# A change to a kernel

A Trainium2 kernel in raw Bass. Each change is traced through the code before it is run; then its result is given, and at the end why.

## The inputs

From the reference program:

~~~python
D_MODEL = 1024
BATCH = 1
SEQ = 512
DEPTH = 2
A_HEAD_DIM = 64
A_Q_HEADS = 8
A_KV_HEADS = 2
WINDOW = 128
ROPE_THETA = 10000.0
B_HEADS = 4
B_HEAD_DIM = 128
B_CONV = 4
B_CHUNK = 64
LRU_WIDTH = D_MODEL
LRU_BLOCKS = 4
LRU_CONV = 4
LRU_C = 8.0
D_FF = 4 * D_MODEL
A_Q_W = A_Q_HEADS * A_HEAD_DIM
A_KV_W = A_KV_HEADS * A_HEAD_DIM
B_W = B_HEADS * B_HEAD_DIM
HYB_SPLITS = (A_Q_W, A_KV_W, A_KV_W, 3 * B_W, B_W, B_HEADS, B_HEADS)
HYB_PROJ = A_Q_W + 2 * A_KV_W + 4 * B_W + 2 * B_HEADS
MIX_W = A_Q_W + B_W
N_HYB = (DEPTH + 1) // 2
N_REC = DEPTH // 2
DN_ALPHA = (2 * DEPTH) ** 0.25
DN_BETA = (8 * DEPTH) ** -0.25
LN_EPS = 1e-5
NORM_EPS = 1e-6
HEAD_DIM = 64
A_GROUPS = ((128, 1), (512, 4), (2048, 16))
A_HEADS_PER_GROUP = 4
A_HEADS = A_HEADS_PER_GROUP * len(A_GROUPS)
A_WIDTH = A_HEADS * HEAD_DIM
B_HEADS_2 = D_MODEL // HEAD_DIM
B_WIDTH = B_HEADS_2 * HEAD_DIM
N_A = DEPTH // 2
N_B = DEPTH - N_A
D_FF_2 = 2816
CONV_W = 3
ROPE_DIM = HEAD_DIM // 4
BLK = 128
def setup_inputs(seed=0):
    out = dict(first_inputs(seed))
    for name, value in second_inputs(seed + 1).items():
        if name != "x":
            out[name + "_2"] = value
    return out
def setup_inputs(seed=0):
    import zlib
    import numpy as np
    out = dict(_drawn_inputs(seed))
    spreads = {}
    factors = {'hyb_sinks': 26.336,
     'hyb_a_log': 3.104,
     'hyb_norm_w': 23.337,
     'rec_b_a': 51.386,
     'rec_b_x': 8.0,
     'conv_b_2': 4.932}
    for name, (base, spread) in spreads.items():
        noise = np.random.default_rng([zlib.crc32(name.encode()), seed]).standard_normal(out[name].shape)
        drawn = base * np.exp(spread * noise) if base else spread * noise
        out[name] = __import__('jax').numpy.asarray(drawn.astype(out[name].dtype))
    for name, factor in factors.items():
        out[name] = (out[name] * factor).astype(out[name].dtype)
    return out
~~~

## The kernel

This version passes the check below. Parts that the changes do not touch are left out, as marked.

~~~python
import numpy as np
import concourse.bass as bass
from concourse import mybir
from contextlib import ExitStack
F = mybir.dt.float32
R = mybir.dt.float32r
B16 = mybir.dt.bfloat16
ACT = mybir.ActivationFunctionType
ALU = mybir.AluOpType
AXX = mybir.AxisListType.X
T = 512
ALPHA = 4 ** 0.25
NRAW, NW = 3, 4
VEC_SIZES = [
# ... lines 15 to 17 left out
    ("bf", 1), ("fcw", 264), ("fcb", 88),
# ... lines 19 to 25 left out
SMALL = ["ident", "onesd", "ones", "rot1", "rot2", "causal"]
C0 = [("cos", 512), ("sin", 512), ("mi", 128), ("ms", 128), ("lv", 896), ("sel", 512), ("slide", 256)]
C2 = [("cos", 512), ("sin", 512), ("dil1", 256), ("dil3", 128), ("sel2", 256)]
def places(parts):
    at, out = 0, {}
    for name, k in parts:
        out[name] = (at, k)
# ... lines 33 to 38 stand in the diff
        out = []
        for q in range(4):
            out += [(f"w1_{l}", q * 8 + m, 8) for m in range(8)]
            out += [(f"w2_{l}", q * 8 + m, 8) for m in range(8)]
        return out
    def ffn(l):
        out = []
        for q, n in enumerate((8, 8, 6)):
            out += [(f"up_{l}", 2 * (q * 8 + i) + s, 8) for i in range(n) for s in range(2)]
            out += [(f"dn{n}_{l}", (q * 8 if n == 8 else 0) + m, n) for m in range(8)]
        return out
    plan += mlp(0)
    plan += [("rin", i, 8) for i in range(8)] + [("rwg", i, 8) for i in range(4)]
    plan += [("rin", i, 8) for i in range(8, 16)]
    plan += [("rwo", i, 8) for i in range(8)]
# ... lines 54 to 60 stand in the diff
class Signal:
    def __init__(self, sem):
        self.sem, self.n, self.value = sem, 0, {}
    def at(self, key, by=1):
        self.n += by
        self.value[key] = self.n
        return self.sem, by
class Lane:
    def __init__(self, e):
        self.e, self.met = e, {}
    def wait_ge(self, signal, key):
        if self.e is COUNT:
            return
        value = signal.value[key]
        if self.met.get(signal, 0) < value:
            self.met[signal] = value
            self.e.wait_ge(signal.sem, value)
class Count:
    def then_inc(self, sem, by):
        return self
# ... lines 81 to 86 left out
def build_program(nc, D):
    with ExitStack() as ctx:
        def sb(name, shape, dt=F):
            return ctx.enter_context(nc.sbuf_tensor(name, shape, dt))
        signals = []
        def signal(name):
            signals.append(Signal(ctx.enter_context(nc.semaphore("s_" + name))))
            return signals[-1]
# ... lines 95 to 97 left out
        X = sb("X", [128, 8, T])
        with nc.sbuf_tensor("XH", [128, 8, T], R) as XH, nc.sbuf_tensor("XL", [128, 8, T], R) as XL:
            pass
        XF = sb("XF", [128, 16, T])
        Y = sb("Y", [128, 8, T])
        TM = sb("TM", [128, 8, T])
        VEC = sb("VEC", [128, NVEC])
        CST = sb("CST", [128, len(SMALL) * 128])
        COL = sb("COL", [128, 256])
        identb = sb("IDB", [128, 128], B16)[:, :]
        causal = sb("CSL", [128, 128], B16)[:, :]
        with nc.sbuf_tensor("H", [128, 32, T], R) as H:
            pass
        AR = sb("AR", [128, 32, T])
        PS = [ctx.enter_context(nc.psum_tensor(f"ps{i}", [128, T], F)) for i in range(8)]
        cst = {n: CST[:, 128 * i:128 * i + 128] for i, n in enumerate(SMALL)}
        ident, ones, onesd = cst["ident"], cst["ones"], cst["onesd"]
        EPS5, EPS6 = COL[:, 254:255], COL[:, 255:256]
        S1, S2, RS = TM[:, 0, :], TM[:, 1, :], TM[:, 2, :]
        XHS, XLS = [XH[:, k, :] for k in range(8)], [XL[:, k, :] for k in range(8)]
        Yf = Y[:, :, :].rearrange("p a b -> p (a b)")
        ARf = AR[:, :, :].rearrange("p a b -> p (a b)")
        at0, n0 = places(C0)
        at2, n2 = places(C2)
        def vec(name, i=0, n=1, lo=0, hi=128):
            a = VEC_AT[name] + i
            return VEC[lo:hi, a:a + n]
        def c_of(base, at, name, lo=0, hi=128):
            a, k = at[name]
            return base[lo:hi, a:a + k]
        def c0(name, lo=0, hi=128):
            return c_of(Yf, at0, name, lo, hi)
        def c2(name, lo=0, hi=128):
            return c_of(ARf[:, 18 * T:], at2, name, lo, hi)
        def f32(ap):
            return ap.bitcast(F)
        def sl(i):
            return AR[:, i, :]
        def run(steps, n=None):
            while n is None or n > 0:
                if next(steps, "end") == "end":
                    break
                n = None if n is None else n - 1
        PLAN = plan_units()
        UNIT = {}
        for u, (name, at, kb) in enumerate(PLAN):
# ... lines 144 to 153 left out
        w_hi, w_lo, unit_done = signal("w_hi"), signal("w_lo"), signal("unit")
        def load_weights(sp, g):
# ... lines 156 to 162 left out
            if g >= NRAW:
                _, _, _, _, before, m = GROUPS[g - NRAW]
                sp.wait_ge(w_lo, before + m - 1)
            sp.e.dma_start(dst, src).then_inc(*raw[g % NRAW].at(g, 16))
        def split_hi(act, upto):
            for u in range(act.units, min(upto, len(PLAN))):
                (g, k), n, s = GROUP_OF[u], PLAN[u][2] * 128, u % NW
                if u == 0:
                    act.wait_ge(raw_first, 0)
                else:
                    act.wait_ge(raw[g % NRAW], g)
                if u >= NW:
                    act.wait_ge(unit_done, u - NW)
                act.e.activation(WH[:, s, 0:n], RAW[:, g % NRAW, k, 0:n], ACT.Copy).then_inc(*w_hi.at(u))
            act.units = max(act.units, min(upto, len(PLAN)))
        def split_lo(dve, upto):
            for u in range(dve.units, min(upto, len(PLAN))):
                (g, k), n, s = GROUP_OF[u], PLAN[u][2] * 128, u % NW
                dve.wait_ge(w_hi, u)
                dve.e.tensor_tensor(WL[:, s, 0:n], RAW[:, g % NRAW, k, 0:n], f32(WH[:, s, 0:n]),
                                    ALU.subtract).then_inc(*w_lo.at(u))
            dve.units = max(dve.units, min(upto, len(PLAN)))
        def split_for(split, lane, us, i, beside=0):
            if i == 0 and beside:
                split(lane, us[0] + NW)
            split(lane, us[i] + NW + (1 if i < beside else 0))
        def claim(pe, b):
            for taken, key in pe.until.pop(b, []):
                pe.wait_ge(taken, key)
# ... lines 192 to 197 left out
        def unit(pe, u, b, xh, xl, ready, fill=None):
            kb = PLAN[u][2]
            claim(pe, b)
            pe.wait_ge(w_lo, u)
            for k in range(kb):
                pe.wait_ge(*ready[k])
                mm = three(pe, PS[b][:, :], u, k, xh[k], xl[k], k == 0, k == kb - 1)
                if k == kb - 1:
                    mm.then_inc(*unit_done.at(u))
                if fill:
                    fill(k)
        def beside(pe, us, banks, xh, xl, ready):
            kb = PLAN[us[0]][2]
            for k in range(kb):
                for u, b in zip(us, banks):
                    if k == 0:
                        claim(pe, b)
                        pe.wait_ge(w_lo, u)
                    pe.wait_ge(*ready[k])
                    mm = three(pe, PS[b][:, :], u, k, xh[k], xl[k], k == 0, k == kb - 1)
                    if k == kb - 1:
                        mm.then_inc(*unit_done.at(u))
                    if (k, u) != (kb - 1, us[-1]):
                        yield
        def unit_tok(pe, us, banks, ready, strided, fill=None):
# ... lines 223 to 229 left out
            for t in range(4):
                c = w * (t % (4 // n))
                out = PS[banks[t * n // 4]][:, c:c + w]
                for k in range(8):
# ... lines 234 to 238 left out
                    mm = pe.e.matmul(out, XL[:, k, tk], wh, start=False, stop=False)
                    if n == 2 and t == 3 and k == 7:
                        mm.then_inc(*unit_done.at(us[0]))
                    mm = pe.e.matmul(out, XH[:, k, tk], wl, start=False, stop=k == 7)
                    if t == 3 and k == 7:
                        mm.then_inc(*unit_done.at(us[-1]))
                    if fill and k % 2:
                        fill(4 * t + k // 2)
        def busy(pe, n):
            for _ in range(n):
                pe.e.matmul(PS[7][:, 0:128], ident, ident, start=True, stop=True)
        def ready_of(stage, n=8):
            return [(x_lo, (stage, k)) for k in range(n)]
        x_in = [signal(f"x_in{m}") for m in range(8)]
        c_vec, c_cst, c_c0, c_c2 = signal("c_vec"), signal("c_cst"), signal("c_c0"), signal("c_c2")
        eps_set, const_b = signal("eps"), signal("const_b")
        x_hi, x_lo, x_mix, x_norm = signal("x_hi"), signal("x_lo"), signal("x_mix"), signal("x_norm")
        ev_act, ev_dve, act_own, dve_own = signal("ev_act"), signal("ev_dve"), signal("act_own"), signal("dve_own")
        st_sq, st_s2, st_s1, st_s1d, st_sum = [signal("st_" + n) for n in ("sq", "s2", "s1", "s1d", "sum")]
        st_m2, st_var, st_r = signal("st_m2"), signal("st_var"), signal("st_r")
        ln_c, ln_p, rs_sq, rs_sum = signal("ln_c"), signal("ln_p"), signal("rs_sq"), signal("rs_sum")
        gate_act, gate_dve, gate_pool = signal("gate_act"), signal("gate_dve"), signal("gate_pool")
        cv_act, cv_dve = signal("cv_act"), signal("cv_dve")
        rp_in, rp_rot, rp_sin, rp_cos, rp_out = [signal("rp_" + n) for n in ("in", "rot", "sin", "cos", "out")]
        nm_sq, nm_sum, nm_ln, nm_rs, nm_out = [signal("nm_" + n) for n in ("sq", "sum", "ln", "rs", "out")]
        at_s, at_mx, at_m, at_x, at_r, at_n = [signal("at_" + n) for n in ("s", "mx", "m", "x", "r", "n")]
        at_t, at_e, at_o, at_out = [signal("at_" + n) for n in ("t", "e", "o", "out")]
        d_pe, d_act = [signal(f"d_pe{h}") for h in range(4)], [signal(f"d_act{h}") for h in range(4)]
        d_dve, d_pool = [signal(f"d_dve{h}") for h in range(4)], [signal(f"d_pool{h}") for h in range(4)]
        pe_own, pool_own = signal("pe_own"), signal("pool_own")
        fox_in, out_done = signal("fox_in"), signal("out_done")
        def tables(act):
            act.e.preload_act_table_set("natural_log_exp_and_others")
        def stat_act(act, n, m, y, ready):
            act.wait_ge(*ready)
            if m == 0:
                if n:
                    act.wait_ge(st_r, n - 1)
                act.e.activation(S2, y, ACT.Square).then_inc(*st_sq.at((n, 0)))
# ... lines 278 to 280 left out
            act.e.activation(TM[:, 6 + m % 2, :], y, ACT.Square).then_inc(*st_sq.at((n, m)))
        def stat_dve(dve, n, m, y, mean):
            if m:
# ... lines 284 to 286 left out
                dve.e.tensor_tensor(S2, S2, TM[:, 6 + m % 2, :], ALU.add).then_inc(*st_s2.at((n, m)))
            if mean and m == 7:
                dve.wait_ge(st_s1, (n, 6))
                dve.e.tensor_tensor(S1, S1, y, ALU.add).then_inc(*st_s1d.at(n))
        def stat_pool(pool, n, m, y, ready):
            if m == 7:
                return
            pool.wait_ge(*ready)
# ... lines 295 to 331 left out
        LN = [("ln1", 0, ("hwo",), "mlp0"), ("ln2", 0, ("mlp", 0, 3), "rin"),
# ... lines 333 to 344 left out
        def layer_norm_dve(dve, n):
            _, _, mix, stage = LN[n]
            stats_end_dve(dve, n)
            for i in range(10):
# ... lines 349 to 354 left out
                if 0 <= m and n < 3:
                    dve.wait_ge(x_norm, (n, m))
                    dve.e.tensor_tensor(XL[:, m, :], X[:, m, :], f32(XH[:, m, :]), ALU.subtract).then_inc(*x_lo.at((stage, m)))
        def layer_norm_pool(pool, n):
            for i in range(8):
                t = TM[:, 3 + i % 3, :]
                pool.wait_ge(ln_c, (n, i))
                pool.wait_ge(st_r, n)
                pool.e.tensor_tensor(t, t, RS, ALU.mult).then_inc(*ln_p.at((n, i)))
        def layer_norm_act(act, n):
            name, l, _, stage = LN[n]
            stats_end_act(act, n, True)
            for m in range(8):
                t = TM[:, 3 + m % 3, :]
                g, b = vec(name + "g", 8 * l + m), vec(name + "b", 8 * l + m)
                act.wait_ge(ln_p, (n, m))
                if n < 3:
                    act.wait_ge(unit_done, UNIT[READ_BEFORE[stage]][-1])
                    act.e.activation(XH[:, m, :], t, ACT.Identity, bias=b, scale=g).then_inc(*x_hi.at((stage, m)))
                act.e.activation(X[:, m, :], t, ACT.Identity, bias=b, scale=g).then_inc(*x_norm.at((n, m)))
                if n == 3:
                    act.wait_ge(x_norm, (n, m))
                    if m > 1:
                        act.wait_ge(rs_sum, ("ln", m - 2))
                    act.e.activation(TM[:, 6 + m % 2, :], X[:, m, :], ACT.Square).then_inc(*rs_sq.at(("ln", m)))
            if n == 3:
# ... lines 381 to 387 stand in the diff
                    if i > 2:
                        dve.wait_ge(x_lo, (stage, i - 3))
                    dve.wait_ge(st_r, r)
                    dve.wait_ge(*X_FROM[stage][i])
                    dve.e.scalar_tensor_tensor(TM[:, 3 + i % 3, :], X[:, i, :], vec(gname, gi + i), RS,
                                               ALU.mult, ALU.mult).then_inc(*ln_c.at((stage, i)))
                m = i - 2
                if 0 <= m:
                    dve.wait_ge(x_hi, (stage, m))
                    dve.e.tensor_tensor(XL[:, m, :], TM[:, 3 + m % 3, :], f32(XH[:, m, :]),
                                        ALU.subtract).then_inc(*x_lo.at((stage, m)))
        def rms_apply_act(act, stage):
            for m in range(8):
                act.wait_ge(unit_done, UNIT[LAST_OF_XH[stage]][-1])
                act.wait_ge(ln_c, (stage, m))
                act.e.activation(XH[:, m, :], TM[:, 3 + m % 3, :], ACT.Copy).then_inc(*x_hi.at((stage, m)))
        def rms_add_dve(dve, n, gi, on_pool, each=None):
            for i in range(10):
                if i < 8:
                    t = TM[:, 3 + i % 3, :]
                    dve.wait_ge(st_r, n)
                    if i > 2:
                        dve.wait_ge(*X_ADDED[n][i - 3])
                    dve.e.scalar_tensor_tensor(t, Y[:, i, :], vec("ng", gi + i), RS, ALU.mult, ALU.mult).then_inc(*ln_c.at((n, "y", i)))
                    if i not in on_pool:
                        dve.wait_ge(ln_c, (n, "y", i))
                        dve.e.tensor_tensor(X[:, i, :], X[:, i, :], t, ALU.add).then_inc(*x_mix.at((("add", n), i)))
                if each and i > 1:
                    each(i - 2)
        def rms_add_pool(pool, n, on_pool):
            for i in on_pool:
                pool.wait_ge(ln_c, (n, "y", i))
# ... lines 420 to 426 stand in the diff
                pe.wait_ge(rs_sq, (n, m))
                pe.e.matmul(PS[6][:, :], onesd, TM[:, 6 + m % 2, :], start=m == 0, stop=m == 7).then_inc(*rs_sum.at((n, m)))
            busy(pe, 12)
            pe.until[6] = [(st_r, (n, "x"))]
        def rms_squares_act(act, n, m):
            act.wait_ge(*X_ADDED[n][m])
            if m > 1:
                act.wait_ge(rs_sum, (n, m - 2))
            act.e.activation(TM[:, 6 + m % 2, :], X[:, m, :], ACT.Square).then_inc(*rs_sq.at((n, m)))
        def rms_end_act(act, n):
            act.wait_ge(rs_sum, (n, 7))
            act.wait_ge(ln_c, (n, "y", 7))
            rstd_act(act, RS, PS[6][:, :], 1.0, EPS6, ("rstd", n, "x")).then_inc(*st_r.at((n, "x")))
        def rms_add_on_pe(pe, n, stage):
            steps = beside(pe, UNIT[stage][:3], (0, 1, 2), XHS, XLS, ready_of(stage))
            claim(pe, 6)
            for m in range(8):
                run(steps, 3 if m < 7 else None)
                pe.wait_ge(rs_sq, (n, m))
                pe.e.matmul(PS[6][:, :], onesd, TM[:, 6 + m % 2, :], start=m == 0, stop=m == 7).then_inc(*rs_sum.at((n, m)))
# ... lines 447 to 503 left out
        def softplus_act(act, own, out, x, tmp, ready):
            u, w, l, d = tmp
            act.wait_ge(*ready)
            act.e.activation(u, x, ACT.Abs).then_inc(*gate_act.at((own, "abs")))
            yield
            act.wait_ge(gate_act, (own, "abs"))
            act.e.activation(u, u, ACT.Exp, scale=-1.0).then_inc(*gate_act.at((own, "exp")))
            yield
            yield
            act.wait_ge(gate_dve, (own, "w"))
            act.e.activation(l, w, ACT.Ln).then_inc(*gate_act.at((own, "ln")))
            yield
            for _ in range(6):
                yield
        def softplus_dve(dve, own, out, x, tmp):
# ... lines 519 to 555 left out
        def rope_act(act, key, u, b, dst, scale, view=lambda bank: bank):
# ... lines 557 to 567 left out
        class Attention:
            def __init__(self, tag, jobs, sbanks, tbanks, lse=False):
                self.tag, self.jobs, self.sbanks, self.tbanks, self.lse = tag, jobs, sbanks, tbanks, lse
            def scores(self, i):
                return PS[self.sbanks[i % len(self.sbanks)]][:, 0:self.jobs[i]["nk"]]
            def turned(self, i):
                return PS[self.tbanks[i % len(self.tbanks)]]
        def acol(i, k):
            return COL[:, 8 * (i % 3) + k:8 * (i % 3) + k + 1]
        def attention_pe(pe, a, out_free):
            tag, jobs, ns, nt = a.tag, a.jobs, len(a.sbanks), len(a.tbanks)
            n = len(jobs)
            def scores(i):
                j = jobs[i]
                nk, w = j["nk"], j["mask"].shape[1]
# ... lines 583 to 590 left out
            for i in range(n + 3):
                t = i - 2
                if 0 <= t < n:
# ... lines 594 to 599 left out
                    for x in range(nb):
                        mm = pe.e.transpose(a.turned(t)[:, 128 * x:128 * x + 128], TM[:, t % 3, 128 * x:128 * x + 128], ident)
# ... lines 602 to 645 left out
        def attention_act(act, a, then):
            tag, jobs, n = a.tag, a.jobs, len(a.jobs)
            for i in range(n + 3):
                t = i - 2
                if 0 <= t < n:
                    nk = jobs[t]["nk"]
                    if t > 1:
                        act.wait_ge(at_o, (tag, t - 2))
                    act.wait_ge(at_t, (tag, t))
                    act.e.activation(TM[:, 3 + t % 2, 0:nk], a.turned(t)[:, 0:nk], ACT.Copy).then_inc(*at_e.at((tag, t)))
                if i < n:
                    j = jobs[i]
                    if i > 2:
                        act.wait_ge(at_t, (tag, i - 3))
                    act.wait_ge(at_m, (tag, i))
                    exp = act.e.activation(TM[:, i % 3, 0:j["nk"]], a.scores(i), ACT.Exp, bias=acol(i, 0), accum_out=acol(i, 1))
                    if "sink" in j:
                        exp = act.e.activation(acol(i, 2), j["sink"], ACT.Exp, bias=acol(i, 0))
                    exp.then_inc(*at_x.at((tag, i)))
                if 0 <= i - 3 < n:
                    then(i - 3)
                yield
        def mix_out_pe(pe, name, n, nk, banks, ahead=None):
# ... lines 669 to 901 left out
        AHEAD_BANKS = {"hwo": (4, 5, 6), "woa": (4, 5, 6), "wob": (3, 4, 5)}
        QKV, Z, QA = [sl(i) for i in range(12)], [sl(12 + i) for i in range(4)], [sl(16 + i) for i in range(4)]
        KA, VA, GR, BR = sl(20), sl(21), sl(22), sl(23)
# ... lines 905 to 1230 left out
            dve.e.tensor_tensor(c_, P, e_, ALU.mult).then_inc(*did.at("at"))
# ... lines 1232 to 1253 left out
                dve.e.tensor_tensor(f_, f_, P, ALU.subtract).then_inc(*did.at(("T", lv)))
# ... lines 1255 to 1325 left out
            def out_free(i):
                j = window_jobs[i]["j"]
                if j:
                    pe.wait_ge(x_lo, ("hwo", j - 1))
                else:
                    claim(pe, 7)
# ... lines 1332 to 1343 left out
            def then(i):
                j = window_jobs[i]["j"]
                if i % 8 == 7:
                    act.wait_ge(at_o, ("win", i))
                    act.e.activation(XH[:, j, :], PS[7][:, :], ACT.Copy).then_inc(*x_hi.at(("hwo", j)))
# ... lines 1349 to 1351 left out
            def then(i):
                j = window_jobs[i]["j"]
                if i % 8 == 7:
                    dve.wait_ge(x_hi, ("hwo", j))
                    dve.e.tensor_tensor(XL[:, j, :], PS[7][:, :], f32(XH[:, j, :]), ALU.subtract).then_inc(*x_lo.at(("hwo", j)))
# ... lines 1357 to 1526 left out
        DQ, DK, DV = [sl(i) for i in range(6)], [sl(6 + i) for i in range(6)], [sl(12 + i) for i in range(6)]
        LC, NM = COL[:, 32:80], COL[:, 80:128]
# ... lines 1529 to 1540 left out
        QKV_UNITS = qkv_units()
# ... lines 1542 to 1549 left out
        DIL = [(0, (0, 1)), (0, (2, 3)), (1, (0, 1)), (1, (2, 3))] + [(jb, (0, 1, 2, 3)) for jb in range(2, 6)]
# ... lines 1551 to 1571 left out
        def dil_col(base, d, hp, n, count=1):
# ... lines 1573 to 1700 left out
        def v_pair_act(act, dst, us, banks):
            act.wait_ge(unit_done, us[1])
            if us[0] % NW > us[1] % NW:
                dst = dst[::-1]
            for i, b in enumerate(banks):
                src = PS[b][:, :].rearrange("p (t n c) -> p t n c", t=2, n=2)
                for n in range(2):
                    v = act.e.activation(dst[n][:, 256 * i:256 * i + 256].rearrange("p (t c) -> p t c", t=2), src[:, :, n, :], ACT.Copy)
            v.then_inc(*ev_act.at(us[1]))
        def dil_exp_act(act, d):
            blocks, _ = dil_blocks(d)
            for hp in range(2):
# ... lines 1713 to 1715 left out
                for n, cols, *_ in blocks:
                    e = act.e.activation(dil_p(d, hp)[:, cols], PS[4 + hp][:, cols], ACT.Exp,
                                         bias=dil_col(NM, d, hp, n), accum_out=dil_col(LC, d, hp, n))
# ... lines 1719 to 1760 left out
        def dil_max_dve(dve, d):
            jb, ns = DIL[d]
            blocks, width = dil_blocks(d)
            for hp in range(2):
# ... lines 1765 to 1768 left out
                else:
                    dve.e.reduce_max(dil_col(NM, d, hp, ns[0], len(ns)), PS[4 + hp][:, :].rearrange("p (a b) -> p a b", a=len(ns)),
                                     AXX, negate=True).then_inc(*dl_m.at((d, hp)))
        def dilated_in_dve(dve):
            us0 = UNIT["qkv"]
            def rope(i):
                _, _, what, jb = QKV_UNITS[i]
# ... lines 1776 to 1845 left out
        def dilated_mix_pe(pe):
            pe.until[4], pe.until[5], pe.until[6] = [[(dl_r, ("sum", g))] for g in range(3)]
            ahead = beside(pe, UNIT["woa"][:3], AHEAD_BANKS["woa"], XHS[:6], XLS[:6], ready_of("woa", 6))
            for jb in range(6):
# ... lines 1850 to 1857 left out
                for d in [d for d in range(8) if DIL[d][0] == jb]:
                    for n, cols, q, k, k0 in dil_blocks(d)[0]:
                        nb = (cols.stop - cols.start) // 128
                        for x in range(nb):
                            for hp in range(2):
                                lo = 64 * hp
                                pe.wait_ge(dl_e, (d, hp))
                                c = k0 + x
                                mm = pe.e.matmul(PS[b][lo:lo + 64, q], DV[jb][:, 128 * c + lo:128 * c + lo + 64],
# ... lines 1867 to 1877 left out
        def dilated_mix_act(act):
            def take(jb):
                act.wait_ge(dl_o, jb)
                act.e.activation(apart(DQ[jb], jb), beside4(PS[jb % 2][:, :], jb), ACT.Copy).then_inc(*dl_v.at(jb))
            take(0)
            for jb in range(6):
# ... lines 1884 to 1888 left out
                act.e.activation(XH[:, jb, :], DQ[jb], ACT.Copy).then_inc(*x_hi.at(("woa", jb)))
                if jb == 2:
                    split_hi(act, UNIT["woa"][0] + NW)
        def dilated_mix_dve(dve):
            for jb in range(6):
                dve.wait_ge(dl_w, jb)
                dve.wait_ge(dl_v, jb)
                dve.e.tensor_tensor(DQ[jb], DQ[jb], PS[2 + jb % 2][:, :], ALU.mult).then_inc(*dl_y.at(jb))
                dve.wait_ge(x_hi, ("woa", jb))
# ... lines 1898 to 2051 stand in the diff
            mix_out_pe(pe, "hwo", 0, 8, AHEAD_BANKS["hwo"], hybrid_mix_pe(pe))
            layer_norm_pe(pe, 0)
            mlp_pe(pe, 0)
            layer_norm_pe(pe, 1)
            recurrent_pe(pe)
# ... lines 2057 to 2061 left out
            mix_y_pe(pe, "woa", 4, 6, dilated_mix_pe(pe))
            stats_end_pe(pe, 4, False)
            rms_add_on_pe(pe, 4, "up_0")
# ... lines 2065 to 2073 left out
        def scalar_engine(act):
# ... lines 2075 to 2086 left out
            rms_apply_act(act, "qkv")
            dilated_in_act(act)
            dilated_mix_act(act)
            mix_y_act(act, "woa", 4, 6)
            stats_end_act(act, 4, False)
            rms_add_on_act(act, 4, 16, "up_0")
            ffn_act(act, 0, 5)
            stats_end_act(act, 5, False)
# ... lines 2095 to 2101 stand in the diff
            stats_end_act(act, 6, False)
            rms_add_on_act(act, 6, 48, "up_1")
            ffn_act(act, 1, 7)
            stats_end_act(act, 7, False)
        def vector_engine(dve):
# ... lines 2107 to 2109 left out
            mix_out_dve(dve, "hwo", 0, AHEAD_BANKS["hwo"], lambda m: (x_in[m], 0))
# ... lines 2111 to 2117 left out
            layer_norm_dve(dve, 3)
            rms_apply_dve(dve, "qkv", "ng", 0, "ln")
            dilated_in_dve(dve)
            dilated_mix_dve(dve)
            mix_y_dve(dve, "woa", 4)
# ... lines 2123 to 2129 stand in the diff
            rms_add_on_dve(dve, 6, 40, 48, "up_1")
            ffn_dve(dve, 1, 7)
            rms_add_dve(dve, 7, 56, ON_POOL[7])
        def gpsimd_engine(pool):
            start_pool(pool)
# ... lines 2135 to 2170 left out
        def _(eng):
            sync_engine(lane(eng))
        @block.tensor
        def _(eng):
            tensor_engine(lane(eng))
        @block.scalar
        def _(eng):
            scalar_engine(lane(eng))
        @block.vector
        def _(eng):
            vector_engine(lane(eng))
        @block.gpsimd
        def _(eng):
# ... lines 2184 to 2238 left out
def kernel(**inputs):
# ... lines 2240 to 2256 left out
    qa, ka, va, qkv, z, be, al = _np.split(w, [512, 640, 768, 2304, 2816, 2820], axis=1)
# ... lines 2258 to 2291 left out
    def at(v, lo):
        out = _np.zeros((128, 1), f)
        out[lo:lo + v.shape[0], 0] = v
        return out
    V = dict(
# ... lines 2297 to 2315 left out
~~~

## The check

Each version is built for the chip and then run in the instruction-level simulator with its race detector on. The run must end, and the outputs must be finite and agree with the reference within bounds. A version can fail by a data race, a semaphore race, a deadlock, NaN or inf, wrong values, a read of memory that it has not written, or a refusal by the build. The simulator fills memory that was never written with NaN and refuses most reads of bytes that still belong to an earlier tile. The race detector takes semaphore waits and drains, with what follows from them, as order. Queue order serves between TensorE's matmuls and transposes, except in the row-tile case below; on another engine it does not order a compute instruction's write after an earlier compute instruction's read, whatever the distance. It also counts as data races, when nothing orders them, two engines on one PSUM bank and 32-partition quadrant, reads included; two matmuls from different row tiles of one tiling mode into one bank and quadrant; and two Pool instructions in which different Q7 cores both read or both write the same 16 partitions, the cores being counted from each operand's start partition. A wait on an engine's compute instruction covers its earlier compute instructions. Most reads of SBUF or PSUM bytes last written under another tensor's name are refused, padding included.

## Change 1, to the kernel above

~~~diff
--- before.py
+++ after.py
@@ -33,6 +33,7 @@
         at += k
     return out, at
 QKV_ORDER = [0, 1, 12, 13, 2, 9, 14, 15, 10, 11, 16, 17, 3, 4, 5, 6, 7, 8]
+KVF_ORDER = [0, 1, 2, 3, 4, 11, 12, 5, 6, 13, 14, 7, 8, 15, 16, 9, 10]
 def plan_units():
     plan = [("hyb", i, 8) for i in range(23)] + [("hwo", i, 8) for i in range(8)]
     def mlp(l):
@@ -54,7 +55,7 @@
     plan += mlp(1)
     plan += [("qkv", i, 8) for i in QKV_ORDER] + [("woa", i, 6) for i in range(8)]
     plan += ffn(0)
-    plan += [("kvf", i, 8) for i in range(17)] + [("wqb", i, 8) for i in range(8)]
+    plan += [("wqb", i, 8) for i in range(8)] + [("kvf", i, 8) for i in KVF_ORDER]
     plan += [("wob", i, 8) for i in range(8)]
     plan += ffn(1)
     return plan
@@ -381,7 +382,7 @@
                 act.wait_ge(rs_sum, ("ln", 7))
                 rstd_act(act, RS, PS[6][:, :], 1.0, EPS6, ("rstd", "ln")).then_inc(*st_r.at("ln"))
         X_FROM = {"qkv": [(x_norm, (3, m)) for m in range(8)]}
-        LAST_OF_XH = {"qkv": "w1_1", "up_0": "woa", "kvf": "up_0", "wqb": "kvf", "up_1": "wob"}
+        LAST_OF_XH = {"qkv": "w1_1", "up_0": "woa", "wqb": "up_0", "kvf": "wqb", "up_1": "wob"}
         def rms_apply_dve(dve, stage, gname, gi, r):
             for i in range(10):
                 if i < 8:
@@ -420,7 +421,7 @@
                 pool.e.tensor_tensor(X[:, i, :], X[:, i, :], TM[:, 3 + i % 3, :], ALU.add).then_inc(*ln_p.at((n, "add", i)))
         ON_POOL = {4: (2, 4, 6), 5: (1, 3, 5), 6: (2, 4, 6), 7: (1, 3, 5)}
         X_ADDED = {n: [(ln_p, (n, "add", i)) if i in ON_POOL[n] else (x_mix, (("add", n), i)) for i in range(8)] for n in ON_POOL}
-        X_FROM["kvf"] = X_FROM["wqb"] = X_ADDED[5]
+        X_FROM["wqb"] = X_ADDED[5]
         def rms_sums_pe(pe, n):
             claim(pe, 6)
             for m in range(8):
@@ -1898,154 +1899,269 @@
                 dve.e.tensor_tensor(XL[:, jb, :], DQ[jb], f32(XH[:, jb, :]), ALU.subtract).then_inc(*x_lo.at(("woa", jb)))
                 if jb == 2:
                     split_lo(dve, UNIT["woa"][0] + NW)
-        QZ, KC, FV = [sl(i) for i in range(16)], [sl(16 + i) for i in range(16)], [Y[:, i, :] for i in range(8)]
-        CR, ONE, NC = TM[0:16, 6, :], TM[0:16, 7, :], TM[0:16, 0, :]
+        FQ, FK, FV = [sl(i) for i in range(8)], [sl(8 + i) for i in range(8)], [Y[:, i, :] for i in range(8)]
+        GAINED = [sl(16 + i) for i in range(8)]
+        CUM = ARf[:, 26 * T:30 * T].bitcast(B16).rearrange("p (j t) -> p j t", j=8)
+        PIECE = ARf[0:16, 30 * T:30 * T + 768].bitcast(B16).rearrange("p (i t) -> p i t", i=3)
+        ONEB = ARf[:, 30 * T + 768:30 * T + 832].bitcast(B16)
+        CR, ONE = TM[0:16, 6, :], TM[0:16, 7, :]
         FROW = [TM[0:16, 3, :], TM[0:16, 4, :], TM[0:16, 5, :], TM[0:16, 0, :], TM[0:16, 1, :]]
+        fx_s, fx_m, fx_x, fx_r, fx_n = [signal("fx_" + n) for n in ("s", "m", "x", "r", "n")]
+        fx_t, fx_e, fx_o, fx_v = [signal("fx_" + n) for n in ("t", "e", "o", "v")]
         def kvf_units():
             us, out, i = UNIT["kvf"], [], 0
-            for what in ["f", 0, 1, "v0", "v2", "v4", "v6"] + list(range(2, 8)):
-                n = 2 if str(what)[0] == "v" else 1
-                out.append((us[i:i + n], [(i + x) % 4 for x in range(n)], what))
+            for what, jb in [("f", 0)] + [(c, 2 * g + x) for g in range(4) for c, x in (("k", 0), ("k", 1), ("vv", 0))]:
+                n = 2 if what == "vv" else 1
+                out.append((us[i:i + n], [(i + x) % 4 for x in range(n)], what, jb))
                 i += n
             return out
+        KVF_UNITS = kvf_units()
+        def places_of(i):
+            return 0 if i < 3 else 16 if KVF_UNITS[i][2] == "vv" else 8
+        FOX = [(jb, n) for jb in range(8) for n in range(4)]
+        FOX_AT = [at + 3 * n for at in (10, 23, 36, 49, 62, 76, 90, 102) for n in range(4)]
+        def fox_p(s, hp):
+            return TM[:, (2 * s + hp) % 6, :]
+        def fox_pt(s, hp, x=None):
+            jb, n = FOX[s]
+            at = (16 + 5 * (jb % 2)) * T + 1280 * hp + 64 * n * (n + 1)
+            return ARf[:, at:at + 128 * (n + 1)] if x is None else ARf[:, at + 128 * x:at + 128 * x + 128]
+        def fox_scores_pe(pe, s):
+            jb, n = FOX[s]
+            nk = 128 * (n + 1)
+            for hp in range(2):
+                lo = 64 * hp
+                if s:
+                    pe.wait_ge(fx_x, (s - 1, hp))
+                else:
+                    claim(pe, 4 + hp)
+                pe.e.matmul(PS[4 + hp][:, 0:nk], ONEB[lo:lo + 3, :], CUM[lo:lo + 3, jb, 0:nk], start=True, stop=False)
+            for hp in range(2):
+                pe.e.matmul(PS[4 + hp][:, nk - 128:nk], identb, causal, start=False, stop=False)
+            pe.wait_ge(ev_act, UNIT["kvf"][KVF_AT["k", jb]])
+            for hp in range(2):
+                lo = 64 * hp
+                pe.e.matmul(PS[4 + hp][:, 0:nk], FQ[jb][lo:lo + 64, 128 * n:128 * n + 128], FK[jb][lo:lo + 64, 0:nk],
+                            start=False, stop=True).then_inc(*fx_s.at((s, hp)))
+        KVF_AT = {(what, jb): us[0] - UNIT["kvf"][0] for us, _, what, jb in KVF_UNITS}
+        def fox_turn_pe(pe, s, hp):
+            _, n = FOX[s]
+            if (s, hp) == (0, 0):
+                claim(pe, 7)
+            else:
+                pe.wait_ge(fx_e, (s, 0) if hp else (s - 1, 1))
+            pe.wait_ge(fx_n, (s, hp))
+            for x in range(n + 1):
+                mm = pe.e.transpose(PS[7][:, 128 * x:128 * x + 128], fox_p(s, hp)[:, 128 * x:128 * x + 128], ident)
+            mm.then_inc(*fx_t.at((s, hp)))
+        def fox_out_pe(pe, jb, ns):
+            if ns[0] == 0:
+                if jb:
+                    pe.wait_ge(fx_v, jb - 1)
+                else:
+                    claim(pe, 6)
+            pe.wait_ge(ev_act, UNIT["kvf"][KVF_AT["vv", jb - jb % 2] + 1])
+            for n in ns:
+                s = 4 * jb + n
+                for x in range(n + 1):
+                    for hp in range(2):
+                        lo = 64 * hp
+                        pe.wait_ge(fx_e, (s, hp))
+                        mm = pe.e.matmul(PS[6][lo:lo + 64, 128 * n:128 * n + 128], FV[jb][:, 128 * x + lo:128 * x + lo + 64],
+                                         fox_pt(s, hp, x), start=x == 0, stop=x == n)
+            if ns[-1] == 3:
+                mm.then_inc(*fx_o.at(jb))
+        def fox_steps_pe(pe):
+            pe.wait_ge(pool_own, "ones")
+            pe.wait_ge(fox_in, 1)
+            place = 0
+            for s, (jb, n) in enumerate(FOX):
+                while place < FOX_AT[s]:
+                    yield
+                    place += 1
+                if s > 1:
+                    fox_turn_pe(pe, s - 2, 0)
+                fox_scores_pe(pe, s)
+                yield
+                place += 1
+                if s > 1:
+                    fox_turn_pe(pe, s - 2, 1)
+                if 0 < jb < 7 and n > 1:
+                    fox_out_pe(pe, jb - 1, (0, 1, 2) if n == 2 else (3,))
+            while place < 112:
+                yield
+                place += 1
+            for s in (30, 31):
+                for hp in range(2):
+                    fox_turn_pe(pe, s, hp)
         def fox_in_pe(pe):
-            ready = ready_of("kvf")
-            run(beside(pe, UNIT["kvf"][:3], (0, 1, 2), XHS, XLS, ready))
-            for us, banks, what in kvf_units():
-                if len(us) == 2:
-                    unit_tok(pe, us, banks, ready, False)
-                elif us[0] >= UNIT["kvf"][3]:
-                    unit(pe, us[0], banks[0], XHS, XLS, ready)
-                for b in banks:
-                    pe.until[b] = [(ev_act, us[-1])]
             wqb, ready = UNIT["wqb"], ready_of("wqb")
             run(beside(pe, wqb[:3], (0, 1, 2), XHS, XLS, ready))
             for i, u in enumerate(wqb):
                 if i >= 3:
                     unit(pe, u, i % 4, XHS, XLS, ready)
-                pe.until[i % 4] = [(ev_act, u), (ev_dve, u)]
+                pe.until[i % 4] = [(ev_act, u)]
+            ready, steps = ready_of("kvf"), fox_steps_pe(pe)
+            for i, (us, banks, what, jb) in enumerate(KVF_UNITS):
+                fill = (lambda k: run(steps, 1)) if i > 2 else None
+                if what == "vv":
+                    unit_tok(pe, us, banks, ready, False, fill)
+                else:
+                    unit(pe, us[0], banks[0], XHS, XLS, ready, fill)
+                for b in banks:
+                    pe.until[b] = [(ev_act, us[-1])]
+            run(steps)
+        def fox_exp_act(act, s):
+            _, n = FOX[s]
+            nk = 128 * (n + 1)
+            for hp in range(2):
+                act.wait_ge(fx_m, (s, hp))
+                if s > 2:
+                    act.wait_ge(fx_t, (s - 3, hp))
+                act.e.activation(fox_p(s, hp)[:, 0:nk], PS[4 + hp][:, 0:nk], ACT.Exp, bias=fox_col(s, hp, 0),
+                                 accum_out=fox_col(s, hp, 1)).then_inc(*fx_x.at((s, hp)))
+        def fox_col(s, hp, k):
+            at = 32 + 8 * (s % 3) + 4 * hp + k
+            return COL[:, at:at + 1]
+        def fox_keep_act(act, s, hp):
+            _, n = FOX[s]
+            act.wait_ge(fx_t, (s, hp))
+            act.e.activation(fox_pt(s, hp), PS[7][:, 0:128 * (n + 1)], ACT.Copy).then_inc(*fx_e.at((s, hp)))
+        def fox_take_act(act, jb):
+            act.wait_ge(fx_o, jb)
+            act.e.activation(FQ[jb], PS[6][:, :], ACT.Copy).then_inc(*fx_v.at(jb))
+        def fox_steps_act(act):
+            place = 0
+            for s, (jb, n) in enumerate(FOX):
+                while place < FOX_AT[s]:
+                    yield
+                    place += 1
+                if 1 < jb and n == 0:
+                    fox_take_act(act, jb - 2)
+                if s > 1:
+                    fox_keep_act(act, s - 2, 0)
+                fox_exp_act(act, s)
+                yield
+                place += 1
+                if s > 1:
+                    fox_keep_act(act, s - 2, 1)
+            while place < 112:
+                yield
+                place += 1
+            for s in (30, 31):
+                for hp in range(2):
+                    fox_keep_act(act, s, hp)
         def fox_in_act(act):
-            gates = softplus_act(act, "f", FROW[0], FROW[0], FROW[1:5], (gate_dve, "-f"))
-            for us, banks, what in kvf_units():
-                u = us[0]
-                if what == "f":
-                    split_for(split_hi, act, UNIT["kvf"], 0, 3)
-                    act.wait_ge(unit_done, u)
-                    act.e.activation(FROW[0], PS[banks[0]][0:16, :], ACT.Identity, bias=vec("bf", 0, 1, 0, 16)).then_inc(*ev_act.at(u))
-                elif len(us) == 2:
-                    v = int(what[1])
-                    if v == 0:
-                        run(gates, 2)
-                    split_hi(act, u + NW)
-                    v_pair_act(act, FV[v:v + 2], us, banks)
-                    split_hi(act, us[1] + NW)
-                    if v < 4:
-                        run(gates, 4)
-                    if v == 4:
-                        run(gates)
-                else:
-                    split_for(split_hi, act, UNIT["kvf"], u - UNIT["kvf"][0], 3)
-                    act.wait_ge(unit_done, u)
-                    act.e.activation(KC[2 * what], PS[banks[0]][:, :], ACT.Copy).then_inc(*ev_act.at(u))
             rms_apply_act(act, "wqb")
             for i, u in enumerate(UNIT["wqb"]):
                 split_for(split_hi, act, UNIT["wqb"], i, 3)
-                if i == 0:
-                    act.wait_ge(pool_own, "zero q")
                 act.wait_ge(unit_done, u)
-                act.e.activation(QZ[2 * i][0:64, :], PS[i % 4][0:64, :], ACT.Copy, scale=0.125).then_inc(*ev_act.at(u))
+                act.e.activation(FQ[i], PS[i % 4][:, :], ACT.Copy, scale=0.125).then_inc(*ev_act.at(u))
+            for m in range(8):
+                act.wait_ge(ln_c, ("kvf", m))
+                act.e.activation(XH[:, m, :], GAINED[m], ACT.Copy).then_inc(*x_hi.at(("kvf", m)))
+            gates = softplus_act(act, "f", FROW[0], FROW[0], FROW[1:5], (gate_dve, "-f"))
+            steps = fox_steps_act(act)
+            for i, (us, banks, what, jb) in enumerate(KVF_UNITS):
+                split_hi(act, us[0] + NW)
+                run(steps, places_of(i))
+                if what == "f":
+                    act.wait_ge(unit_done, us[0])
+                    act.e.activation(FROW[0], PS[banks[0]][0:16, :], ACT.Identity, bias=vec("bf", 0, 1, 0, 16)).then_inc(*ev_act.at(us[0]))
+                    run(gates)
+                elif what == "k":
+                    act.wait_ge(unit_done, us[0])
+                    act.e.activation(FK[jb], PS[banks[0]][:, :], ACT.Copy).then_inc(*ev_act.at(us[0]))
+                else:
+                    v_pair_act(act, FV[jb:jb + 2], us, banks)
+                    split_hi(act, us[1] + NW)
+            run(steps)
+        def fox_max_dve(dve, s):
+            _, n = FOX[s]
+            for hp in range(2):
+                dve.wait_ge(fx_s, (s, hp))
+                dve.e.reduce_max(fox_col(s, hp, 0), PS[4 + hp][:, 0:128 * (n + 1)], AXX, negate=True).then_inc(*fx_m.at((s, hp)))
+        def fox_norm_dve(dve, s):
+            _, n = FOX[s]
+            for hp in range(2):
+                p = fox_p(s, hp)[:, 0:128 * (n + 1)]
+                dve.wait_ge(fx_x, (s, hp))
+                dve.e.reciprocal(fox_col(s, hp, 2), fox_col(s, hp, 1)).then_inc(*fx_r.at((s, hp)))
+                dve.wait_ge(fx_r, (s, hp))
+                dve.e.tensor_scalar(p, p, fox_col(s, hp, 2), None, ALU.mult).then_inc(*fx_n.at((s, hp)))
+        def fox_steps_dve(dve):
+            place = 0
+            for s in range(32):
+                while place < FOX_AT[s]:
+                    yield
+                    place += 1
+                if s:
+                    fox_norm_dve(dve, s - 1)
+                fox_max_dve(dve, s)
+            while place < 112:
+                yield
+                place += 1
+            fox_norm_dve(dve, 31)
+        def gate_pieces_dve(dve):
+            dve.e.memset(ONE, 1.0).then_inc(*gate_dve.at("one"))
+            dve.wait_ge(gate_dve, ("f", "out"))
+            dve.wait_ge(gate_dve, "one")
+            dve.e.tensor_tensor_scan(CR, ONE, FROW[0], 0.0, ALU.mult, ALU.add).then_inc(*gate_dve.at("c"))
+            dve.wait_ge(gate_dve, "c")
+            for i in range(3):
+                dve.e.tensor_copy(PIECE[:, i, :], CR).then_inc(*gate_dve.at(("piece", i)))
+                dve.wait_ge(gate_dve, ("piece", i))
+                if i < 2:
+                    dve.e.tensor_tensor(CR, CR, PIECE[:, i, :], ALU.subtract).then_inc(*gate_dve.at(("rest", i)))
+                    dve.wait_ge(gate_dve, ("rest", i))
         def fox_in_dve(dve):
-            gates = softplus_dve(dve, "f", FROW[0], FROW[0], FROW[1:5])
-            for us, banks, what in kvf_units():
-                u = us[0]
-                if what == "f":
-                    split_for(split_lo, dve, UNIT["kvf"], 0, 3)
-                    dve.wait_ge(ev_act, u)
-                    dve.e.tensor_scalar(FROW[0], FROW[0], -1.0, None, ALU.mult).then_inc(*gate_dve.at("-f"))
-                elif len(us) == 2:
-                    v = int(what[1])
-                    if v == 0:
-                        run(gates, 2)
-                    split_lo(dve, us[1] + NW)
-                    if v < 4:
-                        run(gates, 4)
-                    if v == 4:
-                        run(gates)
-                        dve.e.memset(ONE, 1.0).then_inc(*gate_dve.at("one"))
-                        dve.wait_ge(gate_dve, ("f", "out"))
-                        dve.wait_ge(gate_dve, "one")
-                        dve.e.tensor_tensor_scan(CR, ONE, FROW[0], 0.0, ALU.mult, ALU.add).then_inc(*gate_dve.at("c"))
-                        dve.wait_ge(gate_dve, "c")
-                        dve.e.tensor_scalar(NC, CR, -1.0, None, ALU.mult).then_inc(*gate_dve.at("-c"))
-                else:
-                    split_for(split_lo, dve, UNIT["kvf"], u - UNIT["kvf"][0], 3)
             rms_apply_dve(dve, "wqb", "ng", 32, (5, "x"))
             for i, u in enumerate(UNIT["wqb"]):
                 split_for(split_lo, dve, UNIT["wqb"], i, 3)
-                if i == 0:
-                    dve.wait_ge(pool_own, "zero q")
-                dve.wait_ge(unit_done, u)
-                dve.e.tensor_scalar(QZ[2 * i + 1][64:128, :], PS[i % 4][64:128, :], 0.125, None, ALU.mult).then_inc(*ev_dve.at(u))
+                dve.e.scalar_tensor_tensor(GAINED[i], X[:, i, :], vec("kvn", i), RS, ALU.mult, ALU.mult).then_inc(*ln_c.at(("kvf", i)))
+            for m in range(8):
+                dve.wait_ge(x_hi, ("kvf", m))
+                dve.e.tensor_tensor(XL[:, m, :], GAINED[m], f32(XH[:, m, :]), ALU.subtract).then_inc(*x_lo.at(("kvf", m)))
+            gates = softplus_dve(dve, "f", FROW[0], FROW[0], FROW[1:5])
+            steps = fox_steps_dve(dve)
+            for i, (us, banks, what, jb) in enumerate(KVF_UNITS):
+                split_lo(dve, us[0] + NW)
+                run(steps, places_of(i))
+                if what == "f":
+                    dve.wait_ge(ev_act, us[0])
+                    dve.e.tensor_scalar(FROW[0], FROW[0], -1.0, None, ALU.mult).then_inc(*gate_dve.at("-f"))
+                    run(gates)
+                    gate_pieces_dve(dve)
+                elif what == "vv":
+                    split_lo(dve, us[1] + NW)
+            run(steps)
         def fox_in_pool(pool):
             pool.wait_ge(unit_done, UNIT["dn6_0"][-1])
-            pool.e.memset(AR[:, 0:16, :], 0.0).then_inc(*pool_own.at("zero q"))
-            for i in range(8):
-                pool.wait_ge(ev_act, UNIT["kvf"][1 + i if i < 2 else 9 + i])
-                pool.e.tensor_copy(KC[2 * i + 1], KC[2 * i]).then_inc(*pool_own.at(("k", i)))
-            pool.wait_ge(gate_dve, "-c")
-            pool.wait_ge(pool_own, ("k", 7))
-            for par, lo in ((0, 64), (1, 0)):
-                hs = slice(par, 16, 2)
-                pool.e.dma_start(AR[lo:lo + 1, 16 + par:32:2, :], CR[hs, :]).then_inc(*fox_in.at(("k", par), 16))
-                pool.e.dma_start(AR[lo + 1:lo + 2, 16 + par:32:2, :], ONE[hs, :]).then_inc(*fox_in.at(("k1", par), 16))
-                pool.e.dma_start(AR[lo:lo + 1, par:16:2, :], ONE[hs, :]).then_inc(*fox_in.at(("q1", par), 16))
-                pool.e.dma_start(AR[lo + 1:lo + 2, par:16:2, :], NC[hs, :]).then_inc(*fox_in.at(("q", par), 16))
-        fox_jobs = []
-        for jb in range(8):
-            for hp in range(2):
-                h, lo = 2 * jb + hp, 64 * hp
-                for n in range(4):
-                    nk = 128 * (n + 1)
-                    fox_jobs.append(dict(
-                        q=QZ[h][:, 128 * n:128 * n + 128], k=KC[h][:, 0:nk], nk=nk, mask=causal,
-                        v=[FV[jb][:, 128 * c + lo:128 * c + lo + 64] for c in range(n + 1)],
-                        out=PS[jb % 3][lo:lo + 64, 128 * n:128 * n + 128], jb=jb))
-        foxes = Attention("fox", fox_jobs, (3, 4, 5), (6, 7))
+            pool.e.memset(ONEB, 1.0).then_inc(*pool_own.at("ones"))
+            pool.wait_ge(gate_dve, ("piece", 2))
+            for par in range(2):
+                pool.e.dma_start(CUM[64 * par:64 * par + 3, :, :], PIECE[par:16:2, :, :].rearrange("h i t -> i h t")).then_inc(*fox_in.at(par, 16))
         def fox_mix_pe(pe):
-            def out_free(i):
-                jb = fox_jobs[i]["jb"]
-                if jb > 2:
-                    pe.wait_ge(x_lo, ("wob", jb - 3))
-                else:
-                    claim(pe, jb)
-            pe.wait_ge(fox_in, ("q", 1))
-            pe.wait_ge(ev_dve, UNIT["wqb"][7])
-            pe.wait_ge(ev_act, UNIT["wqb"][7])
-            run(attention_pe(pe, foxes, out_free))
+            for b in (4, 5):
+                pe.until[b] = [(fx_x, (31, b - 4))]
+            pe.until[7] = [(fx_e, (31, 1))]
+            for jb in (6, 7):
+                fox_out_pe(pe, jb, (0, 1, 2, 3))
+            pe.until[6] = [(fx_v, 7)]
             ahead = beside(pe, UNIT["wob"][:3], AHEAD_BANKS["wob"], XHS, XLS, ready_of("wob"))
-            for b in AHEAD_BANKS["wob"]:
-                pe.until[b] = [(at_x, ("fox", 63))]
-            for b in (6, 7):
-                pe.until[b] = [(at_e, ("fox", 63))]
             run(ahead, 21)
-            for jb in (5, 6, 7):
-                pe.until[jb % 3] = [(x_lo, ("wob", jb))]
             return ahead
         def fox_mix_act(act):
-            def then(i):
-                jb = fox_jobs[i]["jb"]
-                if i % 8 == 7:
-                    act.wait_ge(at_o, ("fox", i))
-                    act.e.activation(XH[:, jb, :], PS[jb % 3][:, :], ACT.Copy).then_inc(*x_hi.at(("wob", jb)))
-            run(attention_act(act, foxes, then))
+            act.wait_ge(unit_done, UNIT["kvf"][-1])
+            for jb in range(8):
+                if jb in (0, 1):
+                    fox_take_act(act, 6 + jb)
+                act.e.activation(XH[:, jb, :], FQ[jb], ACT.Copy).then_inc(*x_hi.at(("wob", jb)))
             split_hi(act, UNIT["wob"][0] + NW)
         def fox_mix_dve(dve):
-            def then(i):
-                jb = fox_jobs[i]["jb"]
-                if i % 8 == 7:
-                    dve.wait_ge(x_hi, ("wob", jb))
-                    dve.e.tensor_tensor(XL[:, jb, :], PS[jb % 3][:, :], f32(XH[:, jb, :]), ALU.subtract).then_inc(*x_lo.at(("wob", jb)))
-            run(attention_dve(dve, foxes, then))
+            for jb in range(8):
+                dve.wait_ge(x_hi, ("wob", jb))
+                dve.e.tensor_tensor(XL[:, jb, :], FQ[jb], f32(XH[:, jb, :]), ALU.subtract).then_inc(*x_lo.at(("wob", jb)))
             split_lo(dve, UNIT["wob"][0] + NW)
         def tensor_engine(pe):
             hybrid_in_pe(pe)
@@ -2095,7 +2211,6 @@
             for m in range(8):
                 rms_squares_act(act, 5, m)
             rms_end_act(act, 5)
-            rms_apply_act(act, "kvf")
             fox_in_act(act)
             fox_mix_act(act)
             mix_y_act(act, "wob", 6, 8)
@@ -2123,7 +2238,6 @@
             rms_add_on_dve(dve, 4, 8, 16, "up_0")
             ffn_dve(dve, 0, 5)
             rms_add_dve(dve, 5, 24, ON_POOL[5])
-            rms_apply_dve(dve, "kvf", "kvn", 0, (5, "x"))
             fox_in_dve(dve)
             fox_mix_dve(dve)
             mix_y_dve(dve, "wob", 6)
~~~

### Trace

1. Hunks in order.
 - `KVF_ORDER` is added, and the plan puts `wqb` before `kvf`.
 - `LAST_OF_XH` and `X_FROM` follow that order.
 - The fox section is rewritten. FQ, FK and GAINED are AR slots 0-7, 8-15 and 16-23. CUM is 26-29; PIECE and ONEB sit in 30-31. The P^T slots are 16-25, and FV stays in Y.
 - Banks: 4/5 scores, 7 turns, 6 outputs. New signals are `fx_*`. Scores run as fills inside the kvf units, and `fox_mix_*` ends the job.
 - Two `rms_apply_*` kvf calls go.

2. Plan order. The old map is f=0, k0=1, k1=2, v0=3,4, v2=5,6, v4=7,8, v6=9,10, k2..k7=11..16. `KVF_ORDER` gives f, k0, k1, (3,4), 11, 12, (5,6), 13, 14, (7,8), 15, 16, (9,10). That matches `kvf_units`, whose offsets are vv at 3, 7, 11, 15. Lines 144 to 153 (grouping) are left out, but `QKV_ORDER` already jumps. The `UNIT` order agrees on all engines.

3. Sizes. CUM is 2048 fp32 = 4096 bf16 = 8x512. PIECE is 768 fp32 = 1536 bf16 = 3x512. ONEB is 64 fp32 = 128 bf16, ending at 30T+832, below 32T. `fox_pt` offsets 64n(n+1) are 0, 128, 384, 768, plus 512 = 1280; two hp make 2560 = 5T, so jb parity takes 16-20 and 21-25. Nothing touches CUM at 26. GAINED is overwritten only by `fox_keep_act`, after `fx_t`, after `fx_n`, after the DVE `XL` reads. Closed.

4. Do places agree? Fills: the first vv gives 16, then three groups of 8+8+16, total 112. `FOX_AT` ends at 102+9=111. On all three engines, code at place p runs on resume p+1, and the remainder runs in the final `run(steps)`. PE scores for jb=4 at place 62 need k4, whose unit covers 48-55; ACT evacuates it before the k5 steps. `fox_out_pe` for jb=4 runs at place 83 and needs vv4, places 64-79. No cycle is found. ACT at place 36 (jb=2) takes jb=0, whose `fx_o` comes at place 33.

5. Splits. At i=3 `split_hi(us[0]+NW)` reaches offset 6 and waits for `unit_done` of offset 2, already finished by PE. After the pair, `split_hi(us[1]+NW)` waits for offset 3. The gates run whole at i=0 on ACT and DVE, and each waits only on earlier instructions, the other's or its own. Then `gate_pieces_dve`, the Pool DMAs and `pe.wait_ge(fox_in, 1)` (value 32, both DMAs full) follow. No deadlock.

6. Probabilities. `fox_p(s,hp)` reuses a TM slot after three steps, and `act.wait_ge(fx_t, (s - 3, hp))` closes it. Column 2 is rewritten by `reciprocal` at s after `fx_x(s)`, which follows `fx_t(s-3)`, which follows `fx_n(s-3)`. Column 0 is closed by `fx_x`. Softplus rows TM 0,1,3,4,5 finish before `fox_in`.

7. Banks. Banks 4/5 are refilled after `fx_x(s-1,hp)`, which follows `fx_m`. Bank 7 alternates through `fx_e`; bank 6 goes through `fx_v(jb-1)`. Within bank 5 the matmuls use K=3 at row 64, K=128, and K=64 at row 64: row tiles of different modes, never two row positions of one mode. In bank 6 the halves are separate quadrants, and each n finishes before the next `start` in that quadrant.

8. Arithmetic. The former score added c_k and minus c_q; the latter is constant along a row and cancels in the softmax. Three bf16 pieces carry c_k nearly to fp32. Head 2jb+hp comes from `PIECE[par:16:2]`, matching CUM rows 64*par. The values are right if the DMA moves what its view says.

9. The DMA source: `PIECE[par:16:2, :, :].rearrange("h i t -> i h t")` makes i the leading dim and steps partitions in the second. The Trainium skill's DMA page says such an SBUF-side pattern builds and runs, but takes the partition from dim 0 only and mis-addresses. Whether this simulator reads the pattern flat or in that way is not shown. It is a possible wrong-value or out-of-bounds fault, not certain here.

10. XH and XL. For kvf, ACT writes XH after its loop waited `unit_done` of wqb 7. `XL` follows `x_hi`. GAINED reads X and RS after the waits in `rms_apply_dve`. For wob, `act.wait_ge(unit_done, UNIT["kvf"][-1])` guards XH, and `x_hi` guards XL.

11. The end on ACT: does each `act.e.activation(XH[:, jb, :], FQ[jb], ACT.Copy)` follow the completion of `fox_take_act`, which wrote FQ on the same engine?
 - jb=0: `fox_take_act(act, 6)` waits `fx_o(6)`. PE issued that after `pe.wait_ge(fx_v, 5)`, so takes 0..5 are complete. XH[0] reads FQ[0], ordered.
 - jb=1: take 7 waits `fx_o(7)`, after `fx_v(6)`, so take 6 is ordered. Take 7 then writes FQ[7] and increments `fx_v` to 8.
 - jb=2..6: copies with no wait.
 - jb=7: the copy reads FQ[7]. No wait on `fx_v` at key 7 stands on ACT between them, and no other ACT wait follows take 7. The one use of that key, `pe.until[6] = [(fx_v, 7)]`, is on PE and does not return to ACT before the read.

12. Does something else order it? Six copies lie between, but the stated check counts waits and drains as order and grants queue order only to TensorE. The skill's Vector page measures stale same-engine reads without a semaphore, some on a ScalarE accumulator, and notes that an intervening op hid the Vector case. Distance may make the value right, but it is not a wait. The kernel itself waits at such places, as in `act.wait_ge(x_norm, (n, m))` before squaring X. The read at jb=7 stays unordered.

13. The remaining end: DVE `XL[7]` reads FQ[7] after `x_hi(wob,7)`, an ACT instruction later than take 7, so it is covered. The `wob` prefetch in banks 3-5 claims 4 and 5 through `fx_x(31)`, and bank 3 through `ev_act`.

14. Weighing. The unordered write and read of FQ[7] on ACT is present on every schedule. The DMA pattern of step 9 is the second risk, and its effect depends on how the simulator addresses. Everything else traced holds. The forecast is a data race on FQ[7]; some chance remains that the detector accepts the distance between the two instructions.

Verdict before the run: it fails with a data race (chance of passing: 34 in 100).

### Result

The version was refused by the build.

~~~text
AssertionError: Cannot rearrange SBTensorHandle or PSumTensorHandle across different partitions
  line 2427, in kernel: build_program(nc, D)
  line 2280, in build_program: program(lane(COUNT))
  line 2265, in gpsimd_engine: fox_in_pool(pool)
  line 2143, in fox_in_pool: pool.e.dma_start(CUM[64 * par:64 * par + 3, :, :], PIECE[par:16:2, :, :].rearrange("h i t -> i h t")).then_inc(*fox_in.at(par, 16))
~~~

## Trying a fix

Step 9 flagged this view. The build refuses it in `fox_in_pool` (line 2143): `"h i t -> i h t"` moves heads, which are partitions, behind `i`. Repair: one DMA per piece, heads leading, into one CUM row; PE must wait for the last of six.

~~~diff
--- before.py
+++ after.py
@@ -1974,5 +1974,5 @@
         def fox_steps_pe(pe):
             pe.wait_ge(pool_own, "ones")
-            pe.wait_ge(fox_in, 1)
+            pe.wait_ge(fox_in, (1, 2))
             place = 0
             for s, (jb, n) in enumerate(FOX):
@@ -2141,5 +2141,7 @@
             pool.wait_ge(gate_dve, ("piece", 2))
             for par in range(2):
-                pool.e.dma_start(CUM[64 * par:64 * par + 3, :, :], PIECE[par:16:2, :, :].rearrange("h i t -> i h t")).then_inc(*fox_in.at(par, 16))
+                for i in range(3):
+                    lo = 64 * par + i
+                    pool.e.dma_start(CUM[lo:lo + 1, :, :], PIECE[par:16:2, i, :]).then_inc(*fox_in.at((par, i), 16))
         def fox_mix_pe(pe):
             for b in (4, 5):
~~~

Each source is 8 partitions by 512 and each destination 1 by 8 by 512, the shapes the earlier `CR[hs, :]` DMAs used, so no partition is rearranged. Six DMAs give 96, the value under `(1, 2)`, so every piece has landed. The risk is the fault of step 11: ACT reads FQ[7] at jb=7 six copies after `fox_take_act` wrote it, with no wait. The detector now gets to judge that distance. Chance of passing: 56 in 100.

The patched version failed with a data race.

~~~text
RaceCondition: Single-core race (core 0)
READ(AR) without proper synchronization with prior op WRITE(AR) which is Activation instruction #1305, but this READ is only synchronized with Activation instructions through #1303.
Prior Instruction I-15672 : ACT Activation wait:S[s_fx_o]>=8 out=[dt.float32@AR_set+3584:[[16384, 128], [1, 512]]] in=[dt.float32@ps6_set:[[512, 128], [1, 512]], 0, 1, 0] func=ActivationFunctionType.Copy  update:S[s_fx_v]++1
Current Instruction I-15679 : ACT Activation out=[dt.float32r@XH_set+3584:[[4096, 128], [1, 512]]] in=[dt.float32@AR_set+3584:[[16384, 128], [1, 512]], 0, 1, 0] func=ActivationFunctionType.Copy  update:S[s_x_hi]++1
~~~

### A second try, on top of the first

The run shows that the first fault is gone: the build accepts the DMAs, and the simulator now meets the fault they hid, the one of step 11. AR offset 3584 is 7 x 512, so it is FQ[7]. The prior instruction, Activation #1305, is `fox_take_act(act, 7)`: it waits for `s_fx_o` at 8 and increments `s_fx_v`. The current one is the copy of FQ[7] into XH at 3584, the last of the loop in `fox_mix_act`. Counting back, #1304 is the copy at jb=0 and #1303 is take 6, which take 7's own wait covers through PE's `pe.wait_ge(fx_v, jb - 1)`. Nothing on ACT waits for take 7. A repair has to supply that completion; a wait for `fx_v` at key jb before each copy states what each one reads.

~~~diff
--- before.py
+++ after.py
@@ -2159,4 +2159,5 @@
                 if jb in (0, 1):
                     fox_take_act(act, 6 + jb)
+                act.wait_ge(fx_v, jb)
                 act.e.activation(XH[:, jb, :], FQ[jb], ACT.Copy).then_inc(*x_hi.at(("wob", jb)))
             split_hi(act, UNIT["wob"][0] + NW)
~~~

At jb=7 the wait asks `fx_v` for 8, which only take 7 supplies, and it was issued six copies earlier, so the read is ordered. Keys 0 to 6 are issued before their waits, so no deadlock arises. The copy was the only unwaited read after a take among the printed lines. DMA values, PSUM order and left-out code such as `mix_y_act` stay as risks, since the run stopped at the race before any comparison of outputs. Chance of passing: 85 in 100.

The patched version passed the check.

The run confirms both repairs together: the build accepts the six DMAs, the outputs agree, and the detector accepts the ACT read of FQ[7]; the patched version was not run on a chip. The patch cures both faults. The waits for keys 0 to 6 order nothing new, since the waits inside the two takes already cover those writes; only key 7 does. The change stays whole, and no other printed place needs mending.

## Why change 1 failed

The rule that decides the build is that the partition dim of an SBUF handle must stay in front. The Trainium skill's DMA page states what lies beneath it: for an SBUF-side pattern the DGE takes the partition from dim 0 only, and later dims step inside that partition's row. Before the change the Pool DMAs read `CR[hs, :]`, `ONE[hs, :]` and `NC[hs, :]`, all with partitions leading and none rearranged.

The second rule is the check's: on ACT a read needs a wait or a drain that covers an earlier write by the same engine. Before the change ACT copied from `PS[jb % 3]` after `act.wait_ge(at_o, ("fox", i))`, so PE wrote what it read; staging the outputs in FQ made ACT both writer and reader.

On a chip. The build refuses this version, so no program exists and nothing reaches a chip.

The trace in hindsight. Step 9 had the right line and went wrong in closing it. It took the skill page's "builds and runs" to cover this call; whether the builder's `rearrange` will make such a view from an SBUF handle was not asked. A refusal comes at construction and so before any race. Step 14 then ranked a fault of the run above it.

Steps 11 and 12 were right about FQ[7]. Once the build accepted the DMAs, the detector reported that read, so the distance of six copies did not serve as order and the doubt left in step 14 was unfounded.

To carry over. When a change feeds a DMA from an SBUF view, check that the partition dim still leads after every `rearrange`; a reorder that moves it may be refused by the builder before any data moves. Settle such operand legality before ranking faults that need a run, and still mend those: a refusal hides them.
